# A change to a kernel

A Trainium2 kernel in raw Bass. Each change is traced through the code before it is run; then its result is given, and at the end why.

## The inputs

From the reference program:

~~~python
D_MODEL = 1024
BATCH = 1
SEQ = 256
DEPTH = 2
DEC_BATCH = 8
DEC_SEQ = 16
PAST_LEN = 128
CHUNK = 64
H_A = 4
DH_A = 64
H_B = 4
DK_B = 64
DV_B = 128
GATE_RANK = 16
GATE_TAU = 16.0
GLA_BLOCK = 64
H_C = 4
DH_C = 64
H_IDX = 4
D_IDX = 64
TOPK_MAX = 256
D_FF = 2816
SB_BLOCK = 128
DSA_BLOCK = 64
MACARON_W = 0.5
EPS = 1e-6
MIX_WIDTH = H_A * DH_A + H_B * DV_B + H_C * DH_C
IN_COLS = (H_A * DH_A, H_A * DH_A, H_A * DH_A,
           H_B * DK_B, H_B * DK_B, H_B * DV_B, H_B * DV_B, GATE_RANK,
           H_C * DH_C, DH_C, DH_C, H_IDX * D_IDX, D_IDX, H_IDX)
D_IN = sum(IN_COLS)
SPLIT_POINTS = tuple(int(v) for v in np.cumsum(IN_COLS)[:-1])
kernel_name = 'hybrid_stream_encoder_step'
_drawn_inputs = setup_inputs
def setup_inputs(seed: int = 0) -> dict:
    key = jax.random.key(seed)
    ks = jax.random.split(key, 24)
    nrm = lambda k, shape, s: jax.random.normal(k, shape, jnp.float32) * s
    return {
        'x_prompt': nrm(ks[0], (BATCH, SEQ, D_MODEL), 1.0),
        'x_sample': nrm(ks[1], (DEC_BATCH, DEC_SEQ, D_MODEL), 1.0),
        'cache_k_sb': nrm(ks[2], (DEPTH, DEC_BATCH, PAST_LEN, H_A, DH_A), 1.0),
        'cache_v_sb': nrm(ks[3], (DEPTH, DEC_BATCH, PAST_LEN, H_A, DH_A), 1.0),
        'cache_k_dsa': nrm(ks[4], (DEPTH, DEC_BATCH, PAST_LEN, DH_C), 1.0),
        'cache_v_dsa': nrm(ks[5], (DEPTH, DEC_BATCH, PAST_LEN, DH_C), 1.0),
        'cache_k_idx': nrm(ks[6], (DEPTH, DEC_BATCH, PAST_LEN, D_IDX), 1.0),
        'state_gla': nrm(ks[7], (DEPTH, DEC_BATCH, H_B, DK_B, DV_B), 0.5),
        'c_prompt': nrm(ks[8], (BATCH, D_MODEL), 1.0),
        'c_sample': nrm(ks[9], (DEC_BATCH, D_MODEL), 1.0),
        'w_ada': nrm(ks[10], (DEPTH, D_MODEL, 9 * D_MODEL), 0.5 * D_MODEL ** -0.5),
        'b_ada': nrm(ks[11], (DEPTH, 9 * D_MODEL), 0.01),
        'norm_gains': 1.0 + nrm(ks[12], (DEPTH, 6, D_MODEL), 0.05),
        'w_ffn1_in': nrm(ks[13], (DEPTH, D_MODEL, 2 * D_FF), D_MODEL ** -0.5),
        'w_ffn1_out': nrm(ks[14], (DEPTH, D_FF, D_MODEL), D_FF ** -0.5),
        'w_ffn2_in': nrm(ks[15], (DEPTH, D_MODEL, 2 * D_FF), D_MODEL ** -0.5),
        'w_ffn2_out': nrm(ks[16], (DEPTH, D_FF, D_MODEL), D_FF ** -0.5),
        'w_in': nrm(ks[17], (DEPTH, D_MODEL, D_IN), D_MODEL ** -0.5),
        'w_gla_gate': nrm(ks[18], (DEPTH, GATE_RANK, H_B * DK_B), GATE_RANK ** -0.5),
        'b_gla_gate': nrm(ks[19], (DEPTH, H_B * DK_B), 0.1),
        'gla_norm': 1.0 + nrm(ks[20], (DEPTH, H_B * DV_B), 0.05),
        'w_out': nrm(ks[21], (DEPTH, MIX_WIDTH, D_MODEL), MIX_WIDTH ** -0.5),
    }
def setup_inputs(seed=0):
    import zlib
    import numpy as np
    out = dict(_drawn_inputs(seed))
    spreads = {}
    factors = {}
    for name, (base, spread) in spreads.items():
        noise = np.random.default_rng([zlib.crc32(name.encode()), seed]).standard_normal(out[name].shape)
        drawn = base * np.exp(spread * noise) if base else spread * noise
        out[name] = __import__('jax').numpy.asarray(drawn.astype(out[name].dtype))
    for name, factor in factors.items():
        out[name] = (out[name] * factor).astype(out[name].dtype)
    return out
~~~

## The kernel

This version passes the check below. Parts that the changes do not touch are left out, as marked.

~~~python
from contextlib import ExitStack
import concourse.bass as bass
from concourse import mybir
ALU = mybir.AluOpType
ACT = mybir.ActivationFunctionType
F32 = mybir.dt.float32
F32R = mybir.dt.float32r
AX = mybir.AxisListType.X
P = 128
EPS = 1e-6
MACARON_W = 0.5
GATE_TAU = 16.0
# ... lines 13 to 18 left out
        self.sem = ctx.enter_context(nc.semaphore(name))
        self.per_layer, self.step, self.start, self.before = per_layer, step, start, before
# ... lines 21 to 24 left out
def encoder_program(nc, T):
    x_prompt, x_sample = T["x_prompt"], T["x_sample"]
    _, SEQ, D = x_prompt.shape
    B, S, _ = x_sample.shape
    DEPTH, _, PAST, HA, DH = T["cache_k_sb"].shape
# ... lines 30 to 38 left out
    N = NP + NS
# ... lines 40 to 45 left out
    NK = PAST + 2 * S
    PAIRS = B // 2
    assert (D, N, NP, NS, PAST, S, B, DH, DV, DK, HA, HB) == (1024, 384, 256, 128, 128, 16, 8, 64, 128, 64, 4, 4)
# ... lines 49 to 97 left out
    with ExitStack() as ctx:
        base = (nc.sbuf_base + 63) // 64 * 64
        cursor = [base]
        def place(name, shape, dt=F32, at=None):
            size = 4
            for n in shape[1:]:
                size *= n
            size = (size + 31) // 32 * 32
            if at is None:
                at = cursor[0]
                cursor[0] += size
            return nc.alloc_sbuf_tensor_at(name, shape, dt, offset=at)
        x = place("x", [P, TT, D])
        act_hi = place("act_hi", [P, KD, N], F32R)
        act_lo = place("act_lo", [P, KD, N], F32R)
        w_raw = [place(f"w_raw{i}", [P, 2048]) for i in range(2)]
        w_split_at = [cursor[0]]
        w_hi = [place(f"w_hi{i}", [P, 2048], F32R) for i in range(2)]
        w_split_at.append(cursor[0])
        w_lo = [place(f"w_lo{i}", [P, 2048], F32R) for i in range(2)]
        stage_at = cursor[0]
        w_ada_sb = [place(f"w_ada_sb{i}", [P, 2, 1024]) for i in range(2)]
        stage_end = cursor[0]
        mod = place("mod", [P, 9, KD, NSEQ])
        silu_cT = place("silu_cT", [P, KD, 32])
        params = place("params", [P, P])
        w_gate_sb = place("w_gate_sb", [P, 256])
        head = w_gate_sb[0:24, 0:P]
        params_t = place("params_t", [P, P + 24])
        ident = place("ident", [P, P])
        stat = place("stat", [P, 8 * TT])
        ones_v = place("ones_v", [P, P])
        causal = place("causal", [P, P])
        gla_mask = place("gla_mask", [P, 2, P])
        restart = place("restart", [P, N])
        spread = place("spread", [P, P])
        sb_mask_c = place("sb_mask_c", [32, 32])
        sb_mask = place("sb_mask", [P, 32])
# ... lines 136 to 142 stand in the diff
        sq = place("sq", [P, 2, N])
        sumsq = place("sumsq", [P, N])
        scaled = place("scaled", [P, N])
        cumdecay = place("cumdecay", [P, 2, N])
        ada_rows = place("ada_rows", [P, 256])
        small = place("small", [P, 64])
        gate_low = [rstd[:], sumsq[:]]
        qa_bd = [t[:, 0:B * 32].rearrange("p (b r) -> p b r", r=32) for t in (rstd, sumsq)]
        snT = sq[:].rearrange("p a n -> p (a n)")[:, 0:PAIRS * P].rearrange("p (i r) -> p i r", r=P)
        arena = cursor[0]
        def overlay(offset):
            at = [arena + offset]
            def put(name, shape, dt=F32):
                size = 4
                for n in shape[1:]:
                    size *= n
                t = nc.alloc_sbuf_tensor_at(name, shape, dt, offset=at[0])
                at[0] += (size + 31) // 32 * 32
                assert at[0] <= nc.sbuf_usable_end, (name, at[0] - nc.sbuf_usable_end)
                return t
            return put
        put = overlay(0)
        hid_hi = put("hid_hi", [P, KF, N], F32R)
        hid_lo = put("hid_lo", [P, KF, N], F32R)
        gate_tok = put("gate_tok", [P, 2, D])
        spare_tok = put("spare_tok", [P, D])
        silu_g = put("silu_g", [P, 2, N])
        hid_f32 = put("hid_f32", [P, N])
        put = overlay(KF * N * 4 * 2 + 3 * D * 4)
        square_out = put("square_out", [P, D])
        put = overlay(KF * N * 4)
        y = put("y", [P, KD, NP])
        put = overlay(0)
        first_hi = put("first_hi", [P, 2048], F32R)
# ... lines 177 to 180 left out
        w_ada_slot = [*w_ada_sb, nc.alloc_sbuf_tensor_at("w_ada_s0", [P, 2, 1024], F32, offset=mixing_at), w_ada_g0,
                      *[put(f"w_ada_g{i}", [P, 2, 1024]) for i in (1, 2, 3, 4)]]
        ada_rows_b = nc.alloc_sbuf_tensor_at("ada_rows_b", [P, 256], F32, offset=mixing_at + 8192)
        assert mixing_at + 9216 <= cursor[0] - 4 * 256 - 4 * 64
# ... lines 185 to 190 left out
        phase = NU * N * 4 + TT * TM_W * 4 + 2 * N * 4
        tile_at = lambda u: u * N * 4
        k_sb_raw = nc.alloc_sbuf_tensor_at("k_sb_raw", [P, B, 2 * P], F32, offset=stage_at)
        kc_raw = nc.alloc_sbuf_tensor_at("kc_raw", [P, B, 2, DH], F32, offset=stage_at + 8192)
        ki_raw = nc.alloc_sbuf_tensor_at("ki_raw", [P, B, 2, DH], F32, offset=stage_at + 12288)
        assert stage_end - stage_at == 16384
        put = overlay(phase)
        kcT = put("kcT", [P, B, P])
        kiT = put("kiT", [P, B, P])
        vc_past = put("vc_past", [P, B, 2, DH])
        qc_bd = put("qc_bd", [P, 2, B, 32])
        qi_bd = put("qi_bd", [P, 2, B, 32])
        vc_new = put("vc_new", [P, 2, DH])
        score_at = [phase + 4096 * 3 + 2048 * 2 + 512]
        score = put("score", [P, N + NK])
        left = put("left", [P, N + NK])
        off = put("off", [P, N + NK])
        dsa_at = score_at[0] + 3 * (N + NK) * 4
        dsa_w = put("dsa_w", [P, HA, N])
        put = overlay(dsa_at)
        relu_p = put("relu_p", [P, 2, N])
        relu_s = put("relu_s", [P, PAIRS, NK])
        w_sel = scaled[:, 0:P]
        put = overlay(score_at[0])
        dsa_sw = put("dsa_sw", [P, PAIRS, NK])
        dsa_wT = nc.alloc_sbuf_tensor_at("dsa_wT", [P, HA, N], F32, offset=stage_at + 8192)
        dsa_swT = nc.alloc_sbuf_tensor_at("dsa_swT", [P, PAIRS, P], F32, offset=stage_at + 8192 + HA * N * 4)
        dsa_out = nc.alloc_sbuf_tensor_at("dsa_out", [P, 2, N], F32, offset=stage_at + 8192)
        k_rows = nc.alloc_sbuf_tensor_at("k_rows", [P, 4, 256], F32, offset=stage_at + 8192 + 2 * N * 4)
        gstate = nc.alloc_sbuf_tensor_at("gstate", [P, B, 2, DV], F32, offset=stage_at)
        put = overlay(phase)
        kaT = put("kaT", [P, 2, B, P])
        va_past = put("va_past", [P, B, 2 * P])
        put("apart", [P, 2, B, 32])
# ... lines 225 to 230 stand in the diff
        put = overlay(phase + (2 * B * P + B * 2 * P + 2 * B * 32) * 4)
        gstate_new = put("gstate_new", [P, B, 2, DV])
        put = overlay(tile_at(VA))
        keep_s = put("keep_s", [P, PAIRS, NK])
        sample_rows = keep_s[:].rearrange("p i k -> p (i k)")[:, 0:PAIRS * P]
        put = overlay(tile_at(VB))
        keep = put("keep", [P, HA, N])
        put = overlay(tile_at(QA))
        gla_out = put("gla_out", [P, HB, N])
        assert U_WOUT % 2 == 1
        att = nc.alloc_sbuf_tensor_at("att", [P, TT, HB * P], F32, offset=w_split_at[0])
        first_sqs = nc.alloc_sbuf_tensor_at("first_sqs", [P, 2, N], F32, offset=w_split_at[1])
        gla_sqs = [first_sqs[:, 0, :], first_sqs[:, 1, :], kc_dup[:], ki_dup[:]]
        put = overlay(phase - 2 * N * 4)
        k_in = put("k_in", [P, 2, N])
        k_out = U[:, QC:QC + 2, :]
        q_in = U[:, QI:QI + 2, :]
        q_dec = U[:, QB:QB + 4, :].rearrange("p (c e) n -> p c e n", e=2)
        decay = cumdecay
        put = overlay(tile_at(QC))
        states = put("states", [P, NBP, 2, DV])
        ps = ctx.enter_context(nc.psum_tensor("ps", [P, 8, 512], F32))
        def sig(name, per_layer, step=1, start=0, before=0):
            return Signal(ctx, nc, name, per_layer, step, start, before)
        sem = lambda name: ctx.enter_context(nc.semaphore(name))
        x_landed = sem("x_landed")
        c_zeroed = sem("c_zeroed")
        c_landed = sem("c_landed")
        ident_ready = sem("ident_ready")
        consts_ready = sem("consts_ready")
        silu_c_ready = sem("silu_c_ready")
        cT_mm = sem("cT_mm")
        cT_ready = sem("cT_ready")
        const_mm = sem("const_mm")
# ... lines 265 to 325 left out
        idx_mm = sig("idx_mm", HA)
        idx_relu = sig("idx_relu", HA)
        idx_summed = sig("idx_summed", HA, start=2)
# ... lines 329 to 341 left out
        dsa_tr = sig("dsa_tr", HA + 1)
# ... lines 343 to 377 left out
        gla_inverse = sig("gla_inverse", 1)
# ... lines 379 to 425 left out
        def _(sp):
# ... lines 427 to 447 left out
            for l in range(DEPTH):
# ... lines 449 to 491 left out
                        w_in_regular(i * 2 + (U_WIN + 3 + s), 3 + s, i * 512 + s * 256)
                w_in_regular(U_WIN + 11, 11, 8 * 256)
                for u, chunk in enumerate(WOUT_CHUNKS):
                    slot = (U_WOUT + u) % 2
                    slot_free(U_WOUT + u)
                    for half in range(2):
                        row = (chunk + half) * P
                        sp.dma_start(w_raw[slot][:, half * 1024:(half + 1) * 1024],
                                     T["w_out"][l, row:row + P, :]).then_inc(raw_landed[slot].sem, 16)
                ffn_in(T["w_ffn2_in"], U_F2IN)
                proj_out(T["w_ffn2_out"], U_F2OUT, KF)
                if l < LAST:
                    slot_free(UNITS)
                    hidden_columns(T["w_ffn1_in"], l + 1, 0, 0, 0)
            for k, tile in enumerate(TILES):
                dst = T["y_prompt"][0, tile * P:(tile + 1) * P, :] if tile < 2 else T["y_sample"].rearrange("b s d -> (b s) d")
                for ready, cols in ((x_left_ready, slice(0, 512)), (x_ready, slice(512, 1024))):
                    sp.wait_ge(ready.sem, ready.at(LAST, 2 * TT + k + 1))
                    sp.dma_start(dst[:, cols], x[:, tile, cols]).then_inc(y_stored, 16)
            sp.wait_ge(y_stored, 2 * 16 * TT)
        @block.gpsimd
        def _(pool):
            def keep_where(t, pattern, base, channel, compare, fill):
                pool.affine_select(out=t, in_=t, compare_op=compare, fill=fill, base=base,
                                   pattern=pattern, channel_multiplier=channel)
                pool.drain()
            def load_head(layer):
                pool.dma_start(head[0:16, :], T["b_ada"][layer, 0:2 * D].rearrange("(r p) -> r p", p=P)).then_inc(head_landed.sem, 16)
                pool.dma_start(head[16:24, :], T["norm_gains"][layer, 0].rearrange("(r p) -> r p", p=P)).then_inc(head_landed.sem, 16)
            load_head(0)
            pool.memset(ident[:], 0.0)
            pool.drain()
            keep_where(ident[:], [[-1, P]], 0, 1, ALU.not_equal, 1.0)
            pool.sem_inc(ident_ready, 1)
# ... lines 526 to 532 stand in the diff
            for kind, length in ((0, LP), (1, S)):
                m = gla_mask[:, kind, :]
                keep_where(m, [[1, P]], 0, -1, ALU.is_ge, 0.0)
            pool.memset(restart[:, 0:NP].rearrange("p (n l) -> p n l", l=LP)[:, :, 0:1], 0.0)
            pool.memset(restart[:, NP:N].rearrange("p (n l) -> p n l", l=S)[:, :, 0:1], 0.0)
            for i in range(PAIRS):
                rows = slice(32 * i, 32 * i + 32)
                for c in range(4):
                    keep_where(spread[rows, :].rearrange("p (b c t) -> p b c t", b=2, c=4)[:, :, c, :],
                               [[-16, 2], [-1, 16]], 0, 1, ALU.not_equal, 1.0)
                keep_where(other_seq[rows, 0:16], [[0, 16]], 15, -1, ALU.is_ge, NEG_MASKED)
# ... lines 544 to 549 stand in the diff
            pool.drain()
            for kind, length in ((0, LP), (1, S)):
                m = gla_mask[:, kind, :].rearrange("p (n l) -> p n l", l=length)
                keep_where(m, [[-length, P // length], [0, length]], 0, 1, ALU.is_ge, 0.0)
            pool.affine_select(out=sb_mask_c[:, 0:16], in_=sb_mask_c[:, 0:16], compare_op=ALU.is_ge, fill=1.0,
                               base=15, pattern=[[0, 16]], channel_multiplier=-1)
            pool.drain()
            pool.sem_inc(consts_ready, 1)
            for l in range(DEPTH):
                def pass_gate():
                    pool.sem_inc(pool_gates, 1)
                pool.wait_ge(params_tr.sem, params_tr.at(l, 0))
                pool.wait_ge(gate_mm.sem, gate_mm.at(l, 0))
                pass_gate()
                for dst, src in (
                    (params[0:72, :], T["b_ada"][l].rearrange("(r p) -> r p", p=P)),
                    (params[72:120, :], T["norm_gains"][l].rearrange("g (r p) -> (g r) p", p=P)),
                    (params[120:124, :], T["gla_norm"][l].rearrange("(r p) -> r p", p=P)),
                    (params[124:126, :], T["b_gla_gate"][l].rearrange("(r p) -> r p", p=P)),
                    (w_gate_sb[GB_ROW:GB_ROW + RANK, :], T["w_gla_gate"][l]),
                ):
                    pool.dma_start(dst, src).then_inc(params_landed.sem, 16)
                if l < LAST:
                    pool.wait_ge(head_tr.sem, head_tr.at(l, 0))
                    pass_gate()
                    load_head(l + 1)
                def ada_load(m, layer, component):
                    q, slot = m % 4, ada_order[m]
                    pool.wait_ge(ada_used, ada_before(m))
                    pass_gate()
                    pool.dma_start(w_ada_slot[slot][:],
                                   T["w_ada"][layer, q * 256:(q + 1) * 256, component * 1024:(component + 1) * 1024]
                                   .rearrange("(k p) n -> p k n", p=P)).then_inc(ada_landed[slot], 16)
                def ada_loop(n0, layer, component, count):
# ... lines 584 to 631 left out
                pool.tensor_scalar(q, q, QSCALE, None, ALU.mult)
                pool.drain()
                pool.wait_ge(decay_exp.sem, decay_exp.at(l, 1))
                pool.tensor_tensor(k_out, k_out, k, ALU.mult).then_inc(k_out_ready.sem, 1)
                pool.tensor_tensor(k_in[:], k_in[:], k, ALU.mult)
                pool.tensor_tensor(q_in, q_in, q, ALU.mult).then_inc(qk_ready.sem, 1)
                pool.drain()
                for c, e in ((1, 1), (1, 0), (0, 1), (0, 0)):
                    own = slice(64 * e, 64 * e + 64)
                    pool.tensor_tensor(q_dec[own, c, e, :], q[own, c, :], decay[own, c, :], ALU.mult)
                    pool.drain()
                for c, e in ((1, 1), (1, 0), (0, 1), (0, 0)):
                    other = slice(64 - 64 * e, 128 - 64 * e)
# ... lines 645 to 670 left out
                for h in range(HB):
# ... lines 672 to 675 left out
                    pool.tensor_tensor(gla_out[:, h, :], gla_out[:, h, :], U[:, RB + h, :], ALU.mult).then_inc(gla_gated.sem, 1)
# ... lines 677 to 696 left out
        def _(act):
# ... lines 698 to 726 left out
            for l in range(DEPTH):
# ... lines 728 to 845 left out
                def copy_kvi():
# ... lines 847 to 849 left out
                    for dst, tile in ((ki_dup, KI), (kc_dup, KV)):
                        for rows in (slice(0, 64), slice(64, 128)):
                            ins = act.activation(dst[rows, :], U[0:64, tile, :], ACT.Copy)
                        ins.then_inc(dup_ready.sem, 1)
                def relu_prompts():
                    for h in range(HA):
# ... lines 856 to 867 left out
                def exponentials():
                    act.wait_ge(neg_max_ready.sem, neg_max_ready.at(l, 1))
                    for h in range(HA):
                        for t, cols in enumerate((slice(0, P), slice(P, N))):
# ... lines 872 to 890 left out
                def new_weights(bank, ready):
                    for i in range(PAIRS):
                        rows = slice(32 * i, 32 * i + 32)
                        ins = act.activation(snT[rows, i, :], ps[rows, bank, 0:P], ACT.Copy)
                    ins.then_inc(ready.sem, 1)
                def copy_new_and_values():
                    act.wait_ge(dsa_tr.sem, dsa_tr.at(l, HA + 1))
# ... lines 898 to 904 left out
                def copy_sample_values_and_rows():
                    act.wait_ge(pv_mm.sem, pv_mm.at(l, 3))
                    for h in range(2):
                        rows = slice(64 * h, 64 * h + 64)
# ... lines 909 to 913 left out
                    act.activation(k_rows[:, 2, :], ps[:, 7, 0:256], ACT.Identity, scale=parity[:, 0:1])
                    act.activation(k_rows[:, 3, :], ps[:, 7, 0:256], ACT.Identity, scale=parity[:, 1:2]).then_inc(krow_ready.sem, 1)
# ... lines 916 to 919 left out
                def mix_samples():
                    act.wait_ge(pv_mm.sem, pv_mm.at(l, 6))
                    for h in range(2):
                        rows = slice(64 * h, 64 * h + 64)
# ... lines 924 to 947 left out
                for h in range(HA):
# ... lines 949 to 983 left out
                act.activation(last_std[:], ps[:, GLA_STD_BANK, 0:N], ACT.Sqrt, bias=eps_col).then_inc(gla_std.sem, 1)
# ... lines 985 to 1016 left out
        def _(dve):
# ... lines 1018 to 1026 left out
            def norm_x(k):
                dve.reciprocal(st(k, X_RSTD), st(k, X_STD))
                dve.drain()
                dve.tensor_scalar(own_tok[TILES[k]], x[:, TILES[k], :], st(k, X_RSTD), None, ALU.mult).then_inc(x_normed.sem, 1)
# ... lines 1031 to 1033 left out
            def ada(n, component, bias_at, bank=ADA_BANK_B):
# ... lines 1035 to 1037 left out
                for j in range(2):
                    ins = dve.tensor_tensor(dst[:, :, j, :],
                                            ps[:, bank, j * P:(j + 1) * P].rearrange("p (q s) -> p q s", q=4)[:, :, 0:NSEQ],
                                            bias[:, :, j].unsqueeze(2).broadcast_to([P, 4, NSEQ]), ALU.add)
                ins.then_inc(mod_ready, 1)
            def fold_gain(component, gain_at):
# ... lines 1044 to 1046 left out
                if role == 1:
                    return dve.scalar_tensor_tensor(out=m, in0=m, scalar=1.0, in1=gain, op0=ALU.add, op1=ALU.mult)
                return dve.scalar_tensor_tensor(out=m, in0=m, scalar=1.0 if norm == 1 else MACARON_W, in1=gain,
                                                op0=ALU.mult, op1=ALU.mult)
            samples_4d = lambda t: t.rearrange("p (f b t) -> p f b t", f=KD, t=S)
            def scale_samples(nth):
                dve.wait_ge(sample_tr.sem, sample_tr.at(0, nth))
                dve.tensor_tensor(samples_4d(own_tok[2]), samples_4d(ps[:, 4:6, :].rearrange("p a n -> p (a n)")),
                                  per_seq(3 * (nth % 3) + 1), ALU.mult)
# ... lines 1056 to 1062 left out
            half_of = lambda a: slice(a * KD // 2, (a + 1) * KD // 2)
            scale_samples(0)
            def add_shift_half(a):
                dve.tensor_tensor(mod[:, 0, half_of(a), :], ps[:, ADA_BANK_B, 0:P].rearrange("p (f s) -> p f s", s=32)[:, :, 0:NSEQ],
                                  params_t[:, P + 4 * a:P + 4 * a + 4].unsqueeze(2).broadcast_to([P, 4, NSEQ]), ALU.add
# ... lines 1068 to 1071 left out
            for l in range(DEPTH):
# ... lines 1073 to 1083 left out
                def scale_half(norm, a):
# ... lines 1085 to 1087 left out
                    dve.tensor_tensor(four(half_tok(a)), four(ps[:, banks[a], :]), per_seq(3 * (norm % 3) + 1)[:, half_of(a)], ALU.mult)
                    dve.drain()
                def shift_half(nth, a):
                    four = half_tok(a).rearrange("p (f b t) -> p f b t", f=KD // 2, t=S)
                    dve.tensor_tensor(four, four, per_seq(3 * nth)[:, half_of(a)], ALU.add)
# ... lines 1093 to 1130 left out
                def gate_left(nth, k):
                    tile = TILES[k]
                    dve.wait_ge(y_left_squared.sem, y_left_squared.at(l, TT * nth + k + 1))
                    dve.tensor_scalar(st(k, LEFT_MEAN), st(k, LEFT_SUM), EPS, None, ALU.add).then_inc(y_left_mean.sem, 1)
                    dve.tensor_tensor(own_tok[tile][:, 0:512], y_half(tile, 0), gate_tok[:, tile // 2, 0:512], ALU.mult)
                def gate_right(nth, k):
                    tile = TILES[k]
                    dve.wait_ge(y_right_squared.sem, y_right_squared.at(l, TT * nth + k + 1))
                    dve.tensor_tensor(own_tok[tile][:, 512:1024], y_half(tile, 1), gate_tok[:, tile // 2, 512:1024], ALU.mult)
                def add_y(nth, k):
                    tile = TILES[k]
                    dve.wait_ge(y_std.sem, y_std.at(l, TT * nth + k + 1))
                    dve.reciprocal(st(k, Y_RSTD), st(k, Y_STD))
                    dve.drain()
                    for ready, cols in ((x_left_ready, slice(0, 512)), (x_ready, slice(512, 1024))):
                        dve.scalar_tensor_tensor(out=x[:, tile, cols], in0=own_tok[tile][:, cols], scalar=st(k, Y_RSTD),
                                                 in1=x[:, tile, cols], op0=ALU.mult, op1=ALU.add).then_inc(ready.sem, 1)
# ... lines 1148 to 1151 left out
                def new_x_mean(nth, k):
                    dve.wait_ge(x_left_squared.sem, x_left_squared.at(l, TT * nth + k + 1))
                    dve.tensor_scalar(st(k, X_LEFT_MEAN), st(k, X_LEFT_SUM), EPS, None, ALU.add).then_inc(x_left_mean.sem, 1)
                def new_x_rstd(nth, k):
                    dve.wait_ge(x_std.sem, x_std.at(l, TT * nth + k + 1))
                    dve.reciprocal(st(k, X_RSTD), st(k, X_STD))
                    dve.drain()
                def normalise(k, normed, cols):
                    tile = TILES[k]
                    dve.tensor_scalar(own_tok[tile][:, cols], x[:, tile, cols], st(k, X_RSTD), None, ALU.mult).then_inc(normed.sem, 1)
                def renorm(nth):
                    left, right = slice(0, 512), slice(512, 1024)
# ... lines 1164 to 1192 left out
                def hidden(u0, h0, j, s):
                    split_lo(j + (u0 + s + 1), (u0 + s + 1) % 2)
                    dve.wait_ge(silu_ready.sem, silu_ready.at(l, h0 + s + 1) + j)
                    dve.tensor_tensor(hid_f32[:], silu_g[:, s % 2, :], ps[:, IN_BANK[s % 2] + 1, 0:N], ALU.mult)
# ... lines 1197 to 1278 left out
                def block_diagonal(dst, tile):
                    for c in range(2):
                        for h in range(2):
                            rows = slice(64 * h, 64 * h + 64)
# ... lines 1283 to 1289 left out
                def mix_low_samples():
                    dve.wait_ge(mix_hi.sem, mix_hi.at(l, 3))
                    for h in range(2):
                        rows = slice(64 * h, 64 * h + 64)
# ... lines 1294 to 1296 left out
                def split_gate():
                    dve.wait_ge(gate_mm.sem, gate_mm.at(l, 1))
                    for c in range(2):
                        ins = dve.tensor_scalar(gate_low[c], ps[:, 4 + c, 0:N], params_t[:, 124 + c:125 + c], 0.0, ALU.add, ALU.min)
                    ins.then_inc(gate_split.sem, 1)
                def sum_decays():
# ... lines 1303 to 1306 left out
                    for c in range(2):
                        ins = dve.tensor_tensor_scan(cumdecay[:, c, :], restart[:], gate_low[c], 0.0, ALU.mult, ALU.add)
# ... lines 1309 to 1321 left out
                def sum_index():
                    for h in range(HA):
                        dve.wait_ge(idx_relu.sem, idx_relu.at(l, h + 1))
                        for t, (a, b) in enumerate(((0, P), (P, N))):
                            w = TM[:, t, TM_KI + WI_ROW + h:TM_KI + WI_ROW + h + 1]
                            if h == 0:
                                ins = dve.tensor_scalar(score[:, a:b], relu_p[:, 0, a:b], w, None, ALU.mult)
                            else:
                                ins = dve.scalar_tensor_tensor(out=score[:, a:b], in0=relu_p[:, h % 2, a:b], scalar=w,
                                                               in1=score[:, a:b], op0=ALU.mult, op1=ALU.add)
# ... lines 1332 to 1355 left out
                def select_own_weights():
                    prompt_rounds(5)
                    dve.wait_ge(wsel_mm.sem, wsel_mm.at(l, 1))
                    dve.tensor_tensor(w_sel[:].rearrange("p (i k) -> p i k", k=32), ps[:, 6, 0:P].rearrange("p (i k) -> p i k", k=32),
                                      own_step[:].unsqueeze(1).broadcast_to([P, PAIRS, 32]), ALU.mult).then_inc(wsel_ready.sem, 1)
                    prompt_rounds(6)
                def read_sample_scores():
                    dve.wait_ge(score_s_mm.sem, score_s_mm.at(l, 1))
                    dve.tensor_copy(score[:, N:N + PAST], ps[:, 7, 0:PAST])
                    dve.tensor_tensor(score[:, N + PAST:N + NK], ps[:, 7, PAST:NK], other_seq[:], ALU.add).then_inc(score_s_read.sem, 1)
                    dve.drain()
                def prompt_logits():
                    for h in range(HA):
                        dve.wait_ge(z_mm.sem, z_mm.at(l, h + 1))
                        ins = dve.tensor_tensor(dsa_w[:, h, :], ps[:, 4 + h, 0:N], off[:, 0:N], ALU.add)
# ... lines 1371 to 1375 left out
                    dve.tensor_scalar(small[:, 8:16], small[:, 8:16], -QSCALE, None, ALU.mult).then_inc(neg_max_ready.sem, 1)
# ... lines 1377 to 1380 left out
                def prompt_weights():
# ... lines 1382 to 1384 left out
                    dve.tensor_scalar(small[:, 16:20], small[:, 16:20], -QSCALE, None, ALU.mult).then_inc(neg_max_ready.sem, 1)
# ... lines 1386 to 1388 left out
                    dve.reciprocal(small[:, 24:32], small[:, 24:32])
                    dve.drain()
                    for t, (a, b) in enumerate(((0, P), (P, N))):
                        ins = dve.tensor_tensor(dsa_w[:, :, a:b], dsa_w[:, :, a:b],
                                                small[:, 24 + 4 * t:28 + 4 * t].unsqueeze(2).broadcast_to([P, HA, b - a]), ALU.mult)
                    ins.then_inc(weights_ready.sem, 4)
                def sample_weights():
                    dve.wait_ge(exp_ready.sem, exp_ready.at(l, 2))
                    dve.reciprocal(small[:, 32:36], small[:, 32:36])
                    dve.drain()
                    dve.tensor_tensor(dsa_sw[:], dsa_sw[:], small[:, 32:36].unsqueeze(2).broadcast_to([P, PAIRS, NK]),
                                      ALU.mult).then_inc(weights_ready.sem, 1)
                def copy_dsa_weights():
                    copy_sb_keys(2)
                    copy_sb_keys(3)
                    dve.wait_ge(dsa_tr.sem, dsa_tr.at(l, HA))
# ... lines 1405 to 1426 left out
                dve.tensor_scalar(off[:], left[:], TAKEN_BELOW, LOGIT_OFF, ALU.is_gt, ALU.mult).then_inc(off_ready.sem, 1)
# ... lines 1428 to 1435 left out
                for kind in range(2):
                    dve.wait_ge(att_mm.sem, att_mm.at(l, kind + 1))
                    for e in range(2):
                        for t in ((0, 1), (2,))[kind]:
                            ins = dve.tensor_tensor(att_v[:, t, :, e, :],
                                                    ps[:, 4 + 2 * kind + e, t % 2 * 256:t % 2 * 256 + 256].rearrange("p (c n) -> p c n", n=P),
                                                    gla_mask[:, kind, :].unsqueeze(1).broadcast_to([P, 2, P]), ALU.mult)
                    ins.then_inc(att_ready.sem, 1)
                dve.wait_ge(kv_mm.sem, kv_mm.at(l, 1))
                for n in range(NBP):
                    for c in range(2):
# ... lines 1447 to 1449 left out
                        else:
                            end = LP * n + LP - 1
                            ins = dve.scalar_tensor_tensor(out=states[:, n, c, :], in0=states[:, n - 1, c, :],
                                                           scalar=decay[:, c, end:end + 1], in1=kv, op0=ALU.mult, op1=ALU.add)
# ... lines 1454 to 1458 left out
                for h in range(HA):
# ... lines 1460 to 1463 left out
                    for a, b, at in ((0, P, 0), (P, N, P + 1)):
                        dve.tensor_tensor_scan(rest[:, h, at:at + b - a][:, ::-1], keep[:, h, a:b][:, ::-1], ones_row[:, 0:b - a],
                                               1.0, ALU.mult, ALU.mult)
                    dve.drain()
                    for a, b, at in ((0, P, 0), (P, N, P + 1)):
                        ins = dve.tensor_tensor(keep[:, h, a:b], rest[:, h, at + 1:at + 1 + b - a], rest[:, h, at:at + b - a], ALU.subtract)
                    ins.then_inc(weights_ready.sem, 1)
                dve.wait_ge(keep_ready.sem, keep_ready.at(l, 5))
                dve.tensor_tensor(keep_s[:, :, PAST:NK], keep_s[:, :, PAST:NK], sb_mask[:].unsqueeze(1).broadcast_to([P, PAIRS, 32]), ALU.max)
                dve.drain()
                for i in range(PAIRS):
                    dve.tensor_tensor_scan(rest_s[:, i, 0:NK][:, ::-1], keep_s[:, i, :][:, ::-1], ones_row[:, 0:NK], 1.0, ALU.mult, ALU.mult)
                dve.drain()
                dve.tensor_tensor(keep_s[:], rest_s[:, :, 1:NK + 1], rest_s[:, :, 0:NK], ALU.subtract).then_inc(weights_ready.sem, 1)
                def gla_low(h):
                    dve.wait_ge(gla_hi.sem, gla_hi.at(l, h + 1))
                    dve.tensor_tensor(act_lo[:, 2 + h, :], gla_out[:, h, :], act_hi[:, 2 + h, :].bitcast(F32),
                                      ALU.subtract).then_inc(gla_lo.sem, 1)
                dve.wait_ge(dsa_hi.sem, dsa_hi.at(l, 1))
                dve.tensor_tensor(act_lo[:, 6:8, :], dsa_out[:], act_hi[:, 6:8, :].bitcast(F32), ALU.subtract).then_inc(dsa_lo.sem, 1)
                mix_low_prompts(0)
                mix_low_prompts(1)
                dve.drain()
                dve.wait_ge(kv_mm.sem, kv_mm.at(l, 2))
                for b in range(B):
                    for c in range(2):
                        end = NP + S * b + S - 1
                        ins = dve.scalar_tensor_tensor(out=gstate_new[:, b, c, :], in0=gstate[:, b, c, :],
                                                       scalar=decay[:, c, end:end + 1],
                                                       in1=ps[:, 4 + b // 2, (b % 2 * 2 + c) * P:(b % 2 * 2 + c + 1) * P],
                                                       op0=ALU.mult, op1=ALU.add)
                ins.then_inc(states_ready.sem, 1)
                dve.wait_ge(sample_rows_mm.sem, sample_rows_mm.at(l, 1))
                dve.tensor_copy(sample_rows, ps[:, 0, :]).then_inc(sample_rows_ready.sem, 1)
                mix_low_samples()
# ... lines 1499 to 1505 stand in the diff
                    dve.wait_ge(gla_gated.sem, gla_gated.at(l, h + 1))
                    dve.wait_ge(gla_spread.sem, gla_spread.at(l, h + 1))
                    dve.tensor_tensor(gla_out[:, h, :], gla_out[:, h, :], ps[:, 6 + h % 2, 0:N], ALU.mult).then_inc(gla_f32.sem, 1)
                    if h >= 1:
                        gla_low(h - 1)
                gla_low(HB - 1)
                dve.wait_ge(rows_stored.sem, rows_stored.at(l, 10))
                dve.wait_ge(states_stored.sem, states_stored.at(l, 4))
                spread_gate(1)
                split_lo(U_WOUT + 3, (U_WOUT + 3) % 2)
                split_first_lo(U_F2IN)
                dve.wait_ge(gate_read.sem, gate_read.at(l, 4))
                renorm(1)
                split_by_halves(2)
                if l < LAST:
                    def after_first():
                        read_head()
                        add_gap2()
                    four_hidden(U_F2IN, KF, 0, after_first)
                    four_hidden(U_F2IN, KF, 4, lambda: ada(N_F2, 0, P))
                    done = 8
                    hidden(U_F2IN, KF, done, 0)
                    ada(N_F2 + 1, 1, P + 8)
                    dve.drain()
                    fold_gain(1, P + 16).then_inc(gain_folded, 1)
                else:
                    done = 0
                    hidden(U_F2IN, KF, done, 0)
                    add_gap2()
                hidden(U_F2IN, KF, done, 1)
                with dve.Fori(0, (KF - done - 2) // 2) as i:
                    for s in range(2):
                        hidden(U_F2IN, KF, i * 2 + (done + 2), s)
                proj_out(U_F2OUT, KF // 2, 2)
# ... lines 1540 to 1543 left out
        def _(pe):
# ... lines 1545 to 1618 left out
            for l in range(DEPTH):
# ... lines 1620 to 1625 left out
                def high_products_ahead(bank, hi, lo, nth, between):
                    for f in range(KD):
# ... lines 1628 to 1633 left out
                        for half, at in enumerate((0, 1024)):
                            cols = slice(at + f * P, at + f * P + P)
# ... lines 1636 to 1654 left out
                def column_tiles(bank, hi, lo, ats, stride, nth, midway=None, between=None):
                    for f in range(KD):
# ... lines 1657 to 1661 left out
                        for half, at in enumerate(ats):
                            cols = slice(at + f * stride, at + f * stride + P)
# ... lines 1664 to 1693 left out
                def tile_products(slot, tile, src_hi, src_lo, chunk, kc, first, last):
                    tok = slice(tile * P, (tile + 1) * P)
                    a, al = src_hi[:, chunk, tok], src_lo[:, chunk, tok]
                    cols = [slice(kc * 1024 + half * 512, kc * 1024 + half * 512 + 512) for half in range(2)]
# ... lines 1698 to 1715 left out
                def last_two(u, chunks, src_hi, src_lo, nth, ready, turn_gates=None):
# ... lines 1717 to 1720 left out
                    def last_products(k, halves=range(2)):
                        tok, slot = slice(TILES[k] * P, (TILES[k] + 1) * P), (u + 1) % 2
                        for half in halves:
                            out = y_half(TILES[k], half)
                            for kc in range(2):
                                a, al = src_hi[:, chunks[1] + kc, tok], src_lo[:, chunks[1] + kc, tok]
                                cols = slice(kc * 1024 + half * 512, kc * 1024 + half * 512 + 512)
# ... lines 1728 to 1854 left out
                def scores_prompt(h, bank, q_tile, key, done):
                    rows = slice(64 * (h % 2), 64 * (h % 2) + 64)
# ... lines 1857 to 1874 left out
                def index_prompts():
                    pe.wait_ge(kvi_ready.sem, kvi_ready.at(l, 1))
                    pe.wait_ge(dup_ready.sem, dup_ready.at(l, 2))
                    for h in range(HA):
                        scores_prompt(h, 4 + h, QI, lambda c: ki_dup, idx_mm)
                def turn_dsa_keys():
                    pe.wait_ge(idx_relu.sem, idx_relu.at(l, HA))
# ... lines 1882 to 1899 left out
                def dsa_prompts():
                    pe.wait_ge(score_s_read.sem, score_s_read.at(l, 1))
                    for h in range(HA):
# ... lines 1903 to 1912 left out
                def turn_dsa_weights():
# ... lines 1914 to 1916 left out
                    for h in range(HA):
# ... lines 1918 to 1942 left out
                def sample_values(bank, swT, v_past, v_new, parts):
# ... lines 1944 to 1948 left out
                    for b in range(B):
                        i, b2 = b // 2, b % 2
                        for c in range(parts):
                            cols = slice(64 * b2 + 32 * c, 64 * b2 + 32 * c + width)
# ... lines 1953 to 1986 left out
                for kind, tiles in enumerate(((0, 1), (2,))):
                    for t in tiles:
                        for h in range(HB):
                            e, c = h % 2, h // 2
                            rows = slice(64 * e, 64 * e + 64)
# ... lines 1992 to 1995 left out
                def key_values(banks, tile, halves):
                    for half in range(2):
                        for c in range(2):
                            for e in range(2):
                                for g in range(4):
                                    rows = slice(32 * g, 32 * g + 32)
# ... lines 2002 to 2010 left out
                for h in range(HA):
# ... lines 2012 to 2018 left out
                    m.then_inc(wt_tr.sem, 1)
                pe.wait_ge(gstate_landed.sem, gstate_landed.at(l, 2))
                pe.wait_ge(q_dec_ready.sem, q_dec_ready.at(l, 1))
                for c in range(2):
                    pe.wait_ge(keep_ready.sem, keep_ready.at(l, 2 * c + 2))
                    for t in range(TT):
                        for e in range(2):
                            h = 2 * c + e
                            prompt, sample = gla_banks(h)
                            out = prompt[:, t * P:(t + 1) * P] if t < 2 else sample
                            pe.matmul(out, TM[:, t, TM_VB + h * P:TM_VB + (h + 1) * P],
                                      att[:, t, h * P:(h + 1) * P], start=(t != 1 and e == 0), stop=False, skip_group_check=True)
                    for b in range(B):
                        out = ps[:, 5 + 2 * c, 0:2 * NS].rearrange("p (e n) -> p e n", e=2)[:, :, S * b:S * b + S]
                        m = pe.matmul(out, gstate[:, b, c, :], q_dec[:, c, :, NP + S * b:NP + S * b + S],
                                      start=False, stop=(b == B - 1), skip_group_check=True)
                    m.then_inc(att_read.sem, 1)
                pe.wait_ge(states_ready.sem, states_ready.at(l, NBP))
                pe.wait_ge(kt_ready.sem, kt_ready.at(l, 8))
                pe.wait_ge(bd_ready.sem, bd_ready.at(l, 2))
                scores_samples(qa_bd, lambda c, b: kaT[:, c, b, :], lambda c, i: U[:, KA + c, NP + 32 * i:NP + 32 * i + 32]).then_inc(z_mm.sem, 1)
                def add_states(c):
                    for n in range(1, NBP):
                        out = ps[:, 4 + 2 * c, :].rearrange("p (e n) -> p e n", e=2)[:, :, LP * n:LP * n + LP]
                        m = pe.matmul(out, states[:, n - 1, c, :], q_dec[:, c, :, LP * n:LP * n + LP],
                                      start=False, stop=(n == NBP - 1), skip_group_check=True)
                    m.then_inc(gla_mm.sem, 2)
                def sb_prompt_values(c):
                    pe.wait_ge(wt_ready.sem, wt_ready.at(l, 2 * c + 2))
                    prompt_values(sb_wT, SB_PV_BANK, c, lambda t, h: TM[:, t, TM_VA + 64 * h:TM_VA + 64 * h + 64])
                def gla_means():
                    for h in range(HB):
                        rows = slice(32 * h, 32 * h + 32)
                        m = pe.matmul(ps[rows, GLA_STD_BANK, 0:N], ones_v[:, rows], gla_sqs[h], start=True, stop=True)
# ... lines 2053 to 2060 stand in the diff
                    pe.wait_ge(v_cache_landed[1].sem, v_cache_landed[1].at(l, 1))
                    for i in range(PAIRS):
                        for b2 in range(2):
                            for c in range(2):
                                at = 64 * b2 + 32 * c
                                m = pe.matmul(ps[at:at + 32, 0, i * P:(i + 1) * P], sb_swT[:, i, at:at + 32],
                                              va_past[:, 2 * i + b2, P * c:P * c + P], start=True, stop=True)
                    m.then_inc(sample_rows_mm.sem, 1)
                def new_values_and_turn():
                    pe.wait_ge(wt_ready.sem, wt_ready.at(l, 5))
                    for c in range(2):
                        new_w = snT.rearrange("p i (b2 r) -> p (i b2) r", b2=2)[:, :, 32 * c:32 * c + 32]
                        out = ps[:, SB_SAMPLE_BANK, :].rearrange("p (b r) -> p b r", b=B)[:, :, 32 * c:32 * c + 32]
                        pe.matmul(out, TM[:, 2, TM_VA + P * c:TM_VA + P * c + P], new_w, start=(c == 0), stop=False,
                                  skip_group_check=True)
                    pe.wait_ge(sample_rows_ready.sem, sample_rows_ready.at(l, 1))
                    for i in range(PAIRS):
                        m = pe.matmul(ps[:, SB_SAMPLE_BANK, i * P:(i + 1) * P], sample_rows[:, i * P:(i + 1) * P], ident[:],
                                      start=False, stop=(i == PAIRS - 1), skip_group_check=True)
                    m.then_inc(pv_mm.sem, 1)
                turn_weights(0)
                add_states(0)
                turn_weights(1)
                add_states(1)
                pe.wait_ge(keep_ready.sem, keep_ready.at(l, 5))
                turn_weights(2)
                sb_prompt_values(0)
                turn_weights(3)
                sb_prompt_values(1)
                pe.wait_ge(gla_copied.sem, gla_copied.at(l, HB))
                key_values(4, lambda half: 2, 2)
                pe.wait_ge(weights_ready.sem, weights_ready.at(l, 10))
                for i in range(PAIRS):
# ... lines 2094 to 2111 left out
                for kc in range(2):
                    for tile in TILES:
                        m = tile_products((U_WOUT + 1) % 2, tile, act_hi, act_lo, WOUT_CHUNKS[1] + kc, kc, False, False)
                        if kc == 0 and tile == TILES[1]:
                            pe.wait_ge(gla_inverse.sem, gla_inverse.at(l, 1))
# ... lines 2117 to 2168 left out
~~~

## The check

Each version is built for the chip and then run in the instruction-level simulator with its race detector on. The run must end, and the outputs must be finite and agree with the reference within bounds. A version can fail by a data race, a semaphore race, a deadlock, NaN or inf, wrong values, a read of memory that it has not written, or a refusal by the build. The simulator fills memory that was never written with NaN and refuses most reads of bytes that still belong to an earlier tile.

## Change 1, to the kernel above

~~~diff
--- before.py
+++ after.py
@@ -136,7 +136,7 @@
         own_step = place("own_step", [P, 32])
         head_rows = place("head_rows", [P, P])
         other_seq = place("other_seq", [P, 32])
-        parity = place("parity", [P, 2])
+        parity = place("parity", [P, 3])
         ones_row = place("ones_row", [P, 256])
         mixing_at = cursor[0]
         rstd = place("rstd", [P, N])
@@ -225,6 +225,9 @@
         rest = put("rest", [P, HA, N + 2])
         rest_s = put("rest_s", [P, PAIRS, NK + 1])
         last_std = put("last_std", [P, N])
+        inverse_hi = nc.alloc_sbuf_tensor_at("inverse_hi", [P, N], F32R, offset=mixing_at)
+        inverse_parts = nc.alloc_sbuf_tensor_at("inverse_parts", [P, N], F32R, offset=mixing_at + 3 * N * 4)
+        sixteenth = nc.alloc_sbuf_tensor_at("sixteenth", [P, P], F32R, offset=dsa_at + HA * N * 4)
         put = overlay(phase)
         sb_wT = put("sb_wT", [P, HA, N])
         sb_swT = put("sb_swT", [P, PAIRS, P])
@@ -526,7 +529,7 @@
             pool.memset(params[:], 0.0)
             for t, v in ((ones_v, 1.0 / DV), (causal, 0.0), (gla_mask, 1.0),
                          (restart, 1.0), (spread, 0.0), (sb_mask_c, 0.0), (head_rows, 0.0),
-                         (other_seq, 0.0), (parity, 1.0), (ones_row, 1.0)):
+                         (other_seq, 0.0), (parity, 1.0), (ones_row, 1.0), (sixteenth, 1.0 / 16)):
                 pool.memset(t[:], v)
             pool.drain()
             keep_where(causal[:], [[-1, P]], 0, 1, ALU.is_gt, 1.0)
@@ -544,6 +547,7 @@
                 keep_where(other_seq[rows, 16:32], [[0, 16]], -16, 1, ALU.is_ge, NEG_MASKED)
                 keep_where(parity[rows, 0:1], [[0, 1]], 15, -1, ALU.is_ge, 0.0)
                 keep_where(parity[rows, 1:2], [[0, 1]], -16, 1, ALU.is_ge, 0.0)
+                keep_where(parity[rows, 2:3], [[0, 1]], 15, -1, ALU.is_ge, -1.0)
             keep_where(sb_mask_c[:], [[-1, 32]], 0, 1, ALU.is_gt, 1.0)
             keep_where(head_rows[WI_ROW:WI_ROW + 4, :].rearrange("p (b h t) -> p b h t", b=2, h=4),
                        [[0, 2], [-1, 4], [0, 16]], 0, 1, ALU.not_equal, 1.0)
@@ -1499,7 +1503,13 @@
                 dve.wait_ge(gla_mean_mm.sem, gla_mean_mm.at(l, 1))
                 split_lo(U_WOUT + 1, (U_WOUT + 1) % 2)
                 dve.wait_ge(gla_std.sem, gla_std.at(l, 1))
-                dve.reciprocal(last_std[:], last_std[:]).then_inc(gla_inverse.sem, 1)
+                dve.reciprocal(last_std[:], last_std[:])
+                dve.drain()
+                dve.tensor_copy(inverse_hi[:], last_std[:])
+                dve.tensor_scalar(last_std[:], last_std[:], parity[:, 1:2], None, ALU.mult)
+                dve.drain()
+                dve.scalar_tensor_tensor(out=inverse_parts[:], in0=inverse_hi[:].bitcast(F32), scalar=parity[:, 2:3], in1=last_std[:],
+                                         op0=ALU.mult, op1=ALU.add).then_inc(gla_inverse.sem, 1)
                 for h in range(HB):
                     if h == 2:
                         split_lo(U_WOUT + 2, (U_WOUT + 2) % 2)
@@ -2053,8 +2063,8 @@
                     m.then_inc(gla_mean_mm.sem, 1)
                 def spread_inverse(h0):
                     for h in range(h0, h0 + 2):
-                        row = slice(32 * h, 32 * h + 1)
-                        pe.matmul(ps[:, 6 + h % 2, 0:N], ones_row[row, 0:P], last_std[row, :], start=True, stop=True
+                        rows = slice(32 * h, 32 * h + 32)
+                        pe.matmul(ps[:, 6 + h % 2, 0:N], sixteenth[rows, :], inverse_parts[rows, :], start=True, stop=True
                                   ).then_inc(gla_spread.sem, 1)
                 def past_value_rows():
                     pe.wait_ge(past_turned.sem, past_turned.at(l, 1))
~~~

### Trace

1. Hunks in order.
 - `parity` grows from [P, 2] to [P, 3].
 - Three F32R tensors are added at fixed offsets: `inverse_hi` at `mixing_at`, `inverse_parts` at `mixing_at + 3*N*4`, `sixteenth` at `dsa_at + HA*N*4`.
 - The Pool memset list gains `(sixteenth, 1.0 / 16)`.
 - A `keep_where` fills `parity[:, 2:3]`.
 - DVE replaces one reciprocal by reciprocal, copy, mask and combine; `gla_inverse` moves to the last.
 - `spread_inverse` contracts 32 rows of F32R into banks 6 and 7 instead of one fp32 row.

2. `parity`: 8 and 12 bytes both round to 32, so `mixing_at` does not move. `rstd` occupies 0..1536 from there, `sq` 1536..4608, and `sumsq` 4608..6144. Since `3*N*4` is 4608, `inverse_hi` is exactly `rstd` and `inverse_parts` exactly `sumsq`.

3. Mask values. The memset gives 1.0 everywhere.
 - Column 1 keeps 1 where p-16 >= 0, else 0.
 - Column 2 keeps 1 where 15-p >= 0, else -1.
 - Rows 0..15 of each quadrant: last_std*0 + hi*1 = hi.
 - Rows 16..31: last_std*1 + hi*(-1) = inverse minus hi.

 The loop runs i = 0..3 with `rows` starting at 0, 32, 64, 96, so all 128 partitions are set. Each `keep_where` ends in a drain, and `consts_ready` comes later.

4. Are all 32 rows of a head equal and finite? `gla_means` writes `ps[rows, GLA_STD_BANK, 0:N]` with `ones_v[:, rows]`, 32 identical columns of 1/128. ACT writes `last_std[:]` over all 128 rows and 384 columns. The spread therefore gives (16*hi + 16*lo)/16 = hi + lo. The factor 1/16 is a power of two. A second rounding touches only the low part, so the value is at least as good as a split product.

5. DVE chain. Reciprocal then drain, so the copy and the mask read the new inverse. The mask overwrites `last_std` while the copy before it reads the same bytes: a write after a read on one engine. The Trainium skill's PSUM page calls the VectorE queue strict FIFO, and its Vector page describes reads running ahead of the output pipe. Both instructions use the same element order, so the write likely trails the read, though no wait or drain stands between them. The second drain then precedes the combine, which reads `inverse_hi` and the masked `last_std`. The increment rides on that last instruction. All SBUF inputs start at partition 0, so the quadrant hazard does not arise.

6. Do earlier users of `rstd` and `sumsq` still read them? `gate_low` is read by the decay scan, earlier on DVE. `qa_bd` is read by `scores_samples`, which PE issues before the turns and before `gla_means`, whose printed uses can only follow. DVE waits for `gla_mean_mm.at(l, 1)`, and matmuls complete in program order, so those reads have ended. `snT` lies in `sq`, at 1536..3584, and is not touched.

7. Next writers of `sumsq`. DVE reads PSUM for head h only after `gla_spread.at(l, h + 1)`, so all four spreads have finished before DVE goes on to `renorm(1)`. The slot `w_ada_s0` also starts at `mixing_at` and covers both buffers. Whether `ada_order` sends it a load between the last `snT` read and the spread is in unprinted Pool lines. This remains a small risk.

8. PE wait: `pe.wait_ge(gla_inverse.sem, gla_inverse.at(l, 1))` stands at kc == 0 and tile TILES[1]. The increment count is still one, now after both products. The matmuls for h and h+1 use different row groups but banks 6 and 7, so different row tiles do not share a bank in a pair. For h = 2 the bank is reused; its gating lines are unprinted and only the operands changed there.

9. Operand legality. Both matmul operands are F32R with K = 32 at start rows 0, 32, 64, 96; output is 384 fp32 columns, 1536 bytes, in one bank. Both producers write tensors typed F32R, and 1/16 needs no rounding. The combine reads `inverse_hi` through a bitcast to F32. GpSimd memsets SBUF only. No printed rule refuses this.

10. `sixteenth` in the mixing phase. `score_at` is phase + 16896; three rows of 544*4 add 6528, so `dsa_at` = phase + 23424. `dsa_w` ends at phase + 29568, where `sixteenth` starts. `relu_p` plus `relu_s` end 5632 bytes past `dsa_at`, below it. `kaT`, `va_past`, `apart`, `rest`, `rest_s`, `last_std` end near phase + 28736. `gstate_new` ends at phase + 26624. Nothing printed in this phase overlaps.

11. Does it survive the FFN, having been written only once? With KF = 22, `hid_hi` and `hid_lo` end at 67584, `gate_tok` at 75776, `spare_tok` at 79872, `silu_g` at 82944, `hid_f32` at 84480. `square_out` ends at 83968. Survival needs phase >= 54912. `NU` and `TM_W` are unprinted. The input columns, 3028, fill 24 tiles, agreeing with 12 units of 256, which suggests NU = 24 and 36864 bytes. Token rows for KA 256, VA 256, VB 512, KV 128 and KI 128 would make TM_W = 1280 and 15360 bytes. With 3072 more, phase = 55296 and `sixteenth` is 84864..85376, clear by 384 bytes. This is an inference; a TM_W below 1248 would let `hid_f32` overwrite its head and spoil the spread. The placement of the `w_ada_g` slots is partly unprinted too.

12. Space. Fixed placements: 12288*3 + 16384*4 = 102400. `mod` through `ones_row` add 12544, giving 114944. `rstd`, `sq`, `sumsq`, `scaled`, `cumdecay`, `ada_rows` and `small` add 12032, giving 126976. Adding 85376 gives 212352 plus the base, against 208 KiB = 212992. About 640 bytes remain less the base, which is unprinted. Tight, but it fits for a small base.

13. Weighing. The arithmetic, the drains, the semaphore count and the reuse of `rstd` and `sumsq` hold. The riskiest new access is PE's read of `sixteenth` after an FFN. It is closed by `offset=dsa_at + HA * N * 4`, which on the inferred widths lies past `hid_f32`. If that inference fails, `hid_f32` can overwrite the constant. The forecast is a pass.

Verdict before the run: it passes the check (chance of passing: 72 in 100).

### Result

The version was refused by the build.

~~~text
AssertionError: memset: ap has dtype dt.float32r, which MEMSET cannot write (the compiler back end fails NEFF generation with NCC_IXCG864, an ISA check); memset a float32 bitcast of the access pattern instead, ap.bitcast(dt.float32), which fills it with the constant's float32 bits (a float32r matmul truncates the low 12 mantissa bits of whatever the tile holds)
  line 2176, in kernel: encoder_program(nc, tensors)
  line 515, in encoder_program: @block.gpsimd
  line 533, in _: pool.memset(t[:], v)
~~~

## Trying a fix

The message refuses `pool.memset(t[:], v)`, line 533, because the access pattern has dtype float32r, which MEMSET cannot write. The change set this off: it declares `sixteenth` as `[P, P], F32R` and appends `(sixteenth, 1.0 / 16)` to the list over which that memset loops. Every other printed tensor in the list is placed with the default F32, so the build stops at the last entry. Step 9 of the trace covered this memset and passed it. A repair can fill the same bytes through a float32 pattern and leave the tile F32R for the matmul. The bit pattern of 1/16 has an empty mantissa, so truncation loses nothing. The list entry is the place: the other memsets stay as they are. `inverse_hi` and `inverse_parts` are written by VectorE arithmetic, never by a memset.

~~~diff
--- before.py
+++ after.py
@@ -530,5 +530,5 @@
             for t, v in ((ones_v, 1.0 / DV), (causal, 0.0), (gla_mask, 1.0),
                          (restart, 1.0), (spread, 0.0), (sb_mask_c, 0.0), (head_rows, 0.0),
-                         (other_seq, 0.0), (parity, 1.0), (ones_row, 1.0), (sixteenth, 1.0 / 16)):
+                         (other_seq, 0.0), (parity, 1.0), (ones_row, 1.0), (sixteenth[:].bitcast(F32), 1.0 / 16)):
                 pool.memset(t[:], v)
             pool.drain()
~~~

The memset now receives a float32 pattern over the same 512 bytes per partition, and `t[:]` on a pattern is already used in `w_sel[:].rearrange`. No address, count or order changes. The build never reached the later lines, so they may hide a second fault: whether `sixteenth` lies past `hid_f32` and clear of the `w_ada_g` slots rests on left-out widths, and the reuse of `mixing_at` on left-out lines. The inferred layout leaves room, so a pass is more likely than not. Chance of passing: 73 in 100.

The patched version failed with a data race.

~~~text
RaceCondition: Single-core race (core 0)
WRITE(w_hi1_55) without proper synchronization with prior op WRITE(sixteenth_137) which is Pool instruction #21, but this WRITE is only synchronized with Pool instructions through #9.
Prior Instruction I-673 :  PL Memset out=[dt.float32@sixteenth_137_set:[[128, 128], [1, 128]]] mode=Const constant=1031798784 
Current Instruction I-1315 : ACT Activation wait:S[unit_used]>=2 out=[dt.float32r@w_hi1_55_set:[[2048, 128], [1, 2048]]] in=[dt.float32@w_raw1_53_set:[[2048, 128], [1, 2048]], 0, 1, 0] func=ActivationFunctionType.Copy  update:S[hi_ready]++1
~~~

### A second try, on top of the first

The first fault is gone: the memset of `sixteenth` now builds, and the run shows a placement fault that it hid. The ACT copy into `w_hi1` and the Pool memset of `sixteenth`, Pool instruction #21, write common bytes, while ACT is synchronized with Pool only through #9. `alloc_sbuf_tensor_at` takes an absolute offset, but `dsa_at` counts from `arena`, which only `overlay` adds. So `dsa_at + HA * N * 4` falls among the weight buffers, and a mere wait would still let each split into `w_hi1` destroy the constant. Adding `arena` would rest its survival on the left-out ends of the FFN tiles and `w_ada_g` slots. A repair that keeps the one fill has to supply bytes of its own, so `sixteenth` goes through `place` beside `ones_row`. `inverse_hi` and `inverse_parts` use `mixing_at`, already absolute.

~~~diff
--- before.py
+++ after.py
@@ -139,4 +139,5 @@
         parity = place("parity", [P, 3])
         ones_row = place("ones_row", [P, 256])
+        sixteenth = place("sixteenth", [P, P], F32R)
         mixing_at = cursor[0]
         rstd = place("rstd", [P, N])
@@ -228,5 +229,4 @@
         inverse_hi = nc.alloc_sbuf_tensor_at("inverse_hi", [P, N], F32R, offset=mixing_at)
         inverse_parts = nc.alloc_sbuf_tensor_at("inverse_parts", [P, N], F32R, offset=mixing_at + 3 * N * 4)
-        sixteenth = nc.alloc_sbuf_tensor_at("sixteenth", [P, P], F32R, offset=dsa_at + HA * N * 4)
         put = overlay(phase)
         sb_wT = put("sb_wT", [P, HA, N])
~~~

`sixteenth` shares no byte with a weight buffer or an overlay, so its one memset lasts through both layers, and `consts_ready` follows it. `mixing_at` and `arena` both move up by 512 bytes, so their relative layouts hold. The new risk is space: by the trace's inferred widths about 640 bytes remain after 512 more, and a left-out overlay could reach higher. A later load into `w_ada_s0` over `inverse_parts` also stays possible. A pass is likelier than not. Chance of passing: 77 in 100.

The patched version passed the check.

The run confirms that the bitcast memset and the `place` allocation together pass; no chip run was made. The patch cures both faults and gives up 512 bytes per partition ahead of `arena`. The bitcast was tested alone only as far as the race. "The inferred layout leaves room" is false for the first patch: the offset was absolute and met `w_hi1`. The size of the space left rests on left-out widths.

## Why change 1 failed

The rule comes from the message: a memset may not write a float32r access pattern, though it may write a float32 bitcast of one. The tensors that the loop filled before the change were float32, since `place` defaults to `dt=F32`, and that protected the bare `t[:]`.

The race brought out a second rule. `alloc_sbuf_tensor_at` takes an absolute offset, and only `overlay` adds `arena`. A constant written once needs bytes that no other tile writes between its fill and its last read. Before the change the printed constants had this, because `place` moves `cursor[0]` past each of them.

On a chip. The build refuses this version, so no program exists and nothing reaches a chip.

On a chip. The build refuses this version, so no program exists and nothing reaches a chip.

The trace in hindsight. Step 9 went wrong. It noted "GpSimd memsets SBUF only" and "No printed rule refuses this", so it checked the memory and not the dtype. Setting the `F32R` in `sixteenth`'s allocation beside the loop's bare `t[:]` would have shown a kind of write that no other printed entry of the list made.

Steps 10 to 12 hold a second error: they took `offset=dsa_at + HA * N * 4` as relative to `arena`, although `stage_at` and `mixing_at` in sibling allocations are absolute. With the inferred phase of 55296 the offset is 84864 absolute. `w_hi[1]` spans base + 61440 to base + 69632, so the overlap that the run reported fits that phase only if the base lies between 15232 and 23936, not the small base of step 12. On that phase the margin of about 640 bytes in step 12, repeated in the second try, is not a measured one either. Such a base added to the total of 212352 passes 212992, yet the patched version built, so the usable end must lie above 212992. Step 13 closed nothing when it named that offset as what closes the riskiest access.

To carry over. When a tensor typed float32r joins a shared initialisation loop, check that the filling instruction may write that dtype. For a new `alloc_sbuf_tensor_at`, check whether each term of the offset is absolute or counted from `arena`.
